# A change to a kernel

A Trainium2 kernel in Tile for eight cores. Each change is traced through the code before it is run; then its result is given, and at the end why.

## The inputs

From the reference program:

~~~python
D_MODEL = 1024
BATCH = 1
SEQ = 512
DEPTH = 2
GRID_W = 64
CTX_LEN = 256
Q_BLOCK = 128
ROPE_BASE = 10000.0
LN_EPS = 1e-6
MLA_HEADS = 6
MLA_NOPE = 64
MLA_ROPE = 32
MLA_V = 64
MLA_Q_RANK = 256
MLA_KV_RANK = 128
DIFF_HEADS = 4
DIFF_DIM = 48
DIFF_V = 2 * DIFF_DIM
HY_CH = 256
HY_ORDER = 2
HY_BANDS = 16
HY_EMB = 1 + 2 * HY_BANDS
HY_FILTER_HIDDEN = 64
HY_TARGET = 1e-2
HY_FAST_DECAY_PCT = 0.3
HY_SLOW_DECAY_PCT = 1.5
HY_MIN_RATE = -math.log(HY_TARGET) / HY_SLOW_DECAY_PCT
HY_MAX_RATE = -math.log(HY_TARGET) / HY_FAST_DECAY_PCT
D_FF = 4 * D_MODEL
N_MOD = 6
D_MIX = MLA_HEADS * MLA_V + DIFF_HEADS * DIFF_V + HY_CH
IN_MLA = MLA_Q_RANK + MLA_KV_RANK + MLA_ROPE
IN_DIFF = 2 * DIFF_HEADS * 2 * DIFF_DIM + DIFF_HEADS * DIFF_V
IN_HY = (HY_ORDER + 1) * HY_CH
D_IN = IN_MLA + IN_DIFF + IN_HY
kernel_name = 'hybrid_mla_diffattn_hyena_dit'
F32 = jnp.float32
~~~

The reference program's inputs, by name, type and shape, before any split over the cores:

~~~text
x: bfloat16 [1, 512, 1024]
c: bfloat16 [1, 1024]
ctx: bfloat16 [1, 256, 1024]
c_ctx: bfloat16 [1024]
w_mod: bfloat16 [2, 1024, 6144]
b_mod: bfloat16 [2, 6144]
w_in: bfloat16 [2, 1024, 2336]
mla_q_norm: bfloat16 [2, 256]
w_q_up: bfloat16 [2, 256, 576]
mla_kv_norm: bfloat16 [2, 128]
w_kv_up: bfloat16 [2, 128, 768]
diff_lambda: bfloat16 [2, 4, 48]
diff_subln: bfloat16 [2, 96]
hy_conv_w: bfloat16 [2, 3, 768]
hy_conv_b: bfloat16 [2, 768]
hy_fw1: bfloat16 [2, 33, 64]
hy_fb1: bfloat16 [2, 64]
hy_fw2: bfloat16 [2, 64, 64]
hy_fb2: bfloat16 [2, 64]
hy_fw3: bfloat16 [2, 64, 1024]
hy_fb3: bfloat16 [2, 1024]
hy_bias: bfloat16 [2, 2, 256]
w_out: bfloat16 [2, 1024, 1024]
b_out: bfloat16 [2, 1024]
ln1_g: bfloat16 [2, 1024]
ln1_b: bfloat16 [2, 1024]
w_ff1: bfloat16 [2, 1024, 4096]
b_ff1: bfloat16 [2, 4096]
w_ff2: bfloat16 [2, 4096, 1024]
b_ff2: bfloat16 [2, 1024]
ln2_g: bfloat16 [2, 1024]
ln2_b: bfloat16 [2, 1024]
~~~

## The kernel

This version passes the check below. Parts that the changes do not touch are left out, as marked.

~~~python
import math
import ml_dtypes
import numpy as np
import concourse.bass as bass
from concourse import mybir
BF = mybir.dt.bfloat16
F32 = mybir.dt.float32
AF = mybir.ActivationFunctionType
AL = mybir.AluOpType
AX = mybir.AxisListType
G8 = [list(range(8))]
ALPHA = 4.0 ** 0.25
EPS = 1e-6
CORES = ("core_a", "core_b", "hbm")
def input_shard_spec():
    return {
        "x": (None, CORES, None),
        "ctx": (None, CORES, None),
        "w_ff1": (None, None, CORES),
        "b_ff1": (None, CORES),
        "w_ff2": (None, CORES, None),
    }
def _bf(a):
    return np.ascontiguousarray(a.astype(np.float32)).astype(ml_dtypes.bfloat16)
def _dft(n):
    t = np.arange(n, dtype=np.float64)
    w = 2.0 * math.pi * (t + 0.5) / (2 * n)
    sh = np.outer(t + 0.5, w)
    un = np.outer(t, w)
    mats = np.stack([np.cos(sh), np.sin(sh), np.cos(un), np.sin(un)])
    return _bf(mats.reshape(4, n // 128, 128, n).transpose(2, 0, 1, 3))
def _tables():
    T = {}
# ... lines 34 to 36 left out
    for l in (512, 256):
        t = np.arange(l, dtype=np.float64)
        ang = (2 * math.pi / l) * t[:, None] * np.arange(1, 17)[None, :]
        emb.append(np.concatenate([(t / l)[:, None], np.cos(ang), np.sin(ang)], -1))
    e = np.concatenate(emb, 0).T
    parts = []
# ... lines 43 to 45 left out
    T["emb"] = np.ascontiguousarray(np.concatenate(parts, 0))
    lo = -math.log(1e-2) / 1.5
    hi = -math.log(1e-2) / 0.3
    rates = np.linspace(lo, hi, 256)
    win = []
    for l in (512, 256):
        t = np.arange(l, dtype=np.float64)
        w = np.exp(-(t / l)[:, None] * rates[None, :])
        wb = w.copy()
        wb[0] = 0.0
# ... lines 56 to 65 left out
    for base in (0, 64):
        for d in range(48):
            half, i, second = d // 24, (d % 24) % 12, (d % 24) >= 12
            ang = pos[half] * inv12[i]
            cs[base + d] = np.cos(ang)
            sn[base + d] = np.sin(ang)
# ... lines 72 to 81 left out
    for r in range(8):
        for tt in range(64):
            for half, p in enumerate((r, tt)):
                ang = p * inv8
                for s2 in range(2):
                    sl = slice(half * 16 + s2 * 8, half * 16 + s2 * 8 + 8)
                    m[tt, r, 0, sl] = np.cos(ang)
                    m[tt, r, 1, sl] = np.sin(ang) * (1.0 if s2 else -1.0)
    m = np.tile(m[:, :, :, None, :], (1, 1, 1, 7, 1)).reshape(96, 8, 448)
# ... lines 91 to 95 left out
def kernel(tc, ins, outs):
    nc = tc.nc
    V, S, P, T = nc.vector, nc.scalar, nc.gpsimd, nc.tensor
    tabs = {k: nc.inline_tensor(v, name="tab_" + k) for k, v in _tables().items()}
    pid = nc.sync.partition_id()
    with (
        tc.sbuf_pool(name="sb", bufs=1) as sb,
        tc.psum_pool(name="pa", bufs=8) as pa,
    ):
# ... lines 105 to 108 left out
        def psum(shape=(128, 512), dt=F32):
            return pa.tile(list(shape), dt, name=unit[0], tag="A")
        def psumb():
            return psum((128, 1024), BF)
        _n = [0]
        def st(shape, dt=BF, name=None, tag=None):
            _n[0] += 1
            nm = name or ("t%d" % _n[0])
            return sb.tile(list(shape), dt, name=nm, tag=tag or nm)
        def mm(out, lhsT, rhs, start, stop):
            lastmm[0] = T.matmul(out, lhsT=lhsT, rhs=rhs, start=start, stop=stop)
        lastmm = [None]
        def gated(load, ins=None):
            first[0] = (ins or lastmm[0]).ins
            load()
            first[0] = None
        first = [None]
        def dma(**kw):
            d = nc.sync.dma_start(**kw)
            if first[0] is not None:
                tc.add_manual_dep(d.ins, first[0].name, mybir.DependencyInfo(mybir.DependencyClass.Sync, mybir.DependencyReason.DATA), reason="paced load")
                first[0] = None
            return d
        def bc(ap, shape):
            return ap.to_broadcast(list(shape))
        XS, CS = slice(0, 64), slice(64, 96)
        SL = (XS, CS)
        TN = (64, 32)
        crow = st([16, 128], name="crow")
        dma(out=crow[0:8, :], in_=ins["c"][0].rearrange("(k p) -> k p", p=128))
        dma(out=crow[8:16, :], in_=ins["c_ctx"][:].rearrange("(k p) -> k p", p=128))
        ident = st([128, 128], name="ident")
        dma(out=ident[:], in_=tabs["ident"][:])
        xtok = st([96, 1024], name="xtok", tag="f_h1")
        dma(out=xtok[0:64, :], in_=ins["x"][0])
        wmv = [ins["w_mod"][l].rearrange("(k p) f -> p k f", p=128) for l in range(2)]
        def load_wm(l, lo, n, tag):
            t = st([128, 8, n], name="wm%d_%d" % (l, lo), tag=tag)
            dma(out=t[:], in_=wmv[l][:, :, bass.ds(pid * n + lo, n)])
            return t
        dma(out=xtok[64:96, :], in_=ins["ctx"][0])
        wmA0 = load_wm(0, 0, 256, "wmA")
        bmrow = st([96, 128], name="bmrow")
        dma(out=bmrow[:], in_=ins["b_mod"][:].rearrange("l (k p) -> (l k) p", p=128))
        emb = st([99, 768], name="emb", tag="hid")
        dma(out=emb[:], in_=tabs["emb"][:])
        fw1b = st([99, 2, 64], name="fw1b")
        for a in range(3):
            dma(out=fw1b[33 * a:33 * a + 33], in_=ins["hy_fw1"][:].rearrange("l k f -> k l f"))
        frow = st([2, 128], name="frow")
        dma(out=frow[0:1, :], in_=ins["hy_fb1"][:].rearrange("l f -> (l f)").unsqueeze(0))
        dma(out=frow[1:2, :], in_=ins["hy_fb2"][:].rearrange("l f -> (l f)").unsqueeze(0))
        W = [K() for _ in range(2)]
        def load_mla_in(l):
            w = W[l]
            w.win = ins["w_in"][l].rearrange("(k p) f -> p k f", p=128)
            w.mla = st([128, 8, 416], name="w_mla")
            dma(out=w.mla[:], in_=w.win[:, :, 0:416])
        def load_mla_up(l):
            w = W[l]
            w.qup = st([128, 2, 576], name="w_qup")
            dma(out=w.qup[:], in_=ins["w_q_up"][l].rearrange("(k p) f -> p k f", p=128))
            w.kvup = st([128, 768], name="w_kvup")
            dma(out=w.kvup[:], in_=ins["w_kv_up"][l])
        wsl = st([128, 8, 304], name="w_sl")
        P.memset(wsl[:, :, 48:64], 0.0)
        def load_sl_h(l):
            w = W[l]
            w.sl = wsl
            for j in range(3):
                dma(out=w.sl[:, :, 112 + 32 * j:144 + 32 * j], in_=w.win[:, :, bass.ds(pid * 32 + 1568 + 256 * j, 32)])
        def load_sl_d(l):
            w = W[l]
            dma(out=w.sl[:, :, 0:48], in_=w.win[:, :, bass.ds(pid * 48 + 416, 48)])
            dma(out=w.sl[:, :, 64:112], in_=w.win[:, :, bass.ds(pid * 48 + 800, 48)])
            dma(out=w.sl[:, :, 208:304], in_=w.win[:, :, bass.ds((pid // 2) * 96 + 1184, 96)])
        load_mla_in(0)
        fw2b = st([128, 64], name="fw2b")
        dma(out=fw2b[:], in_=ins["hy_fw2"][:].rearrange("l k f -> (l k) f"))
        hrow = st([10, 96], name="hrow")
        dma(out=hrow[0:6, :].rearrange("p (j c) -> p j c", j=3),
            in_=ins["hy_conv_w"][:].rearrange("l t (j c) -> (l t) j c", j=3)[:, :, bass.ds(pid * 32, 32)])
        dma(out=hrow[8:10, :].rearrange("p (j c) -> p j c", j=3),
            in_=ins["hy_conv_b"][:].rearrange("l (j c) -> l j c", j=3)[:, :, bass.ds(pid * 32, 32)])
        dma(out=hrow[6:8, :], in_=ins["diff_subln"][:])
        qrow = st([14, 128], name="qrow")
        dma(out=qrow[0:4, :], in_=ins["mla_q_norm"][:].rearrange("l (k p) -> (l k) p", p=128))
        dma(out=qrow[4:6, :], in_=ins["mla_kv_norm"][:])
        dma(out=qrow[6:14, :], in_=ins["b_ff1"][:].rearrange("l (k p) -> (l k) p", p=128))
        load_sl_h(0)
        fw3b = st([128, 4, 32], name="fw3b")
        win = st([128, 6, 2, 32], F32, name="win")
        f3v = ins["hy_fw3"][:].rearrange("l k (o c) -> (l k) o c", o=4)
        fb3b = st([1, 2, 4, 32], name="fb3b")
        hbb = st([1, 2, 2, 32], name="hbb")
        mrope = st([96, 2, 7, 32], name="mrope")
        dcos = st([112, 512], name="dcos")
        dsin = st([112, 512], name="dsin")
        dperm = st([112, 112], name="dperm")
        dik = st([112, 48], name="dik")
        X = K()
        def load_first():
            load_sl_d(0)
            load_mla_up(0)
            dma(out=fw3b[:], in_=f3v[:, :, bass.ds(pid * 32, 32)])
            dma(out=fb3b[:], in_=ins["hy_fb3"][:].rearrange("l (o c) -> l o c", o=4)[:, :, bass.ds(pid * 32, 32)].unsqueeze(0))
            dma(out=hbb[:], in_=ins["hy_bias"][:, :, bass.ds(pid * 32, 32)].unsqueeze(0))
            dma(out=win[:].rearrange("p t d c -> p t (d c)"), in_=tabs["win"][:, :, bass.ds(pid * 64, 64)])
            dma(out=dperm[:], in_=tabs["dperm"][:])
            dma(out=dcos[:], in_=tabs["dcos"][:])
            dma(out=dsin[:], in_=tabs["dsin"][:])
            dma(out=dik[:], in_=tabs["dik"][:])
            dma(out=mrope[:].rearrange("p a b c -> p (a b c)"), in_=tabs["mrope"][:, bass.ds(pid, 1), :].squeeze(1))
            load_dftu()
        def load_dftu():
            X.dftxu = st([128, 2, 4, 512], name="dftxu", tag="w_ff2")
            for a in range(2):
                dma(out=X.dftxu[:, a], in_=tabs["dftx"][:, 2 + a])
        def load_dft():
            X.dftx = st([128, 2, 4, 512], name="dftx")
            for a in range(2):
                dma(out=X.dftx[:, a], in_=tabs["dftx"][:, a])
            X.dftc = st([128, 4, 2, 256], name="dftc")
            dma(out=X.dftc[:], in_=tabs["dftc"][:])
        def load_mod():
            X.lamr = st([128, 2, 4, 48], name="lamr")
            dma(out=X.lamr[:], in_=ins["diff_lambda"][:].partition_broadcast(128))
            X.prow = st([96, 128], name="prow")
            for i, nm in enumerate(["b_out", "ln1_g", "ln1_b", "ln2_g", "ln2_b", "b_ff2"]):
                dma(out=X.prow[16 * i:16 * i + 16, :], in_=ins[nm][:].rearrange("l (k p) -> (l k) p", p=128))
            X.wmB0 = load_wm(0, 2048, 512, "wmB0")
        def load_mod1():
            X.wmA1 = load_wm(1, 0, 256, "wmA")
            X.wmB1 = load_wm(1, 2048, 512, "wmB1")
        def load_out(l):
            w = W[l]
            w.om = st([128, 3, 1024], name="w_om")
            w.od = st([96, 4, 1024], name="w_od")
            w.oh = st([128, 2, 1024], name="w_oh")
            dma(out=w.om[:], in_=ins["w_out"][l][0:384].rearrange("(k p) f -> p k f", p=128))
            for r in range(8):
                dma(out=w.oh[16 * r:16 * r + 16], in_=ins["w_out"][l][768 + 32 * r:800 + 32 * r].rearrange("(j c) f -> c j f", c=16))
            dma(out=w.od[:], in_=ins["w_out"][l][384:768].rearrange("(k p) f -> p k f", p=96))
        def load_ff1(l):
            w = W[l]
            w.ff1 = st([128, 8, 512], name="w_ff1")
            for a in range(2):
                dma(out=w.ff1[:, :, 256 * a:256 * a + 256], in_=ins["w_ff1"][l].rearrange("(k p) f -> p k f", p=128)[:, :, 256 * a:256 * a + 256])
        def load_ff2(l):
            w = W[l]
            w.ff2 = st([128, 4, 1024], name="w_ff2")
            for a in range(2):
                dma(out=w.ff2[:, :, 512 * a:512 * a + 512], in_=ins["w_ff2"][l].rearrange("(k p) f -> p k f", p=128)[:, :, 512 * a:512 * a + 512])
        avg = st([128, 128], name="avg")
        V.memset(avg[:], 1.0 / 1024)
        ones = st([128, 128], name="ones")
        V.memset(ones[:], 1.0)
        zer = st([128, 128], name="zer")
        V.memset(zer[:], 0.0)
        avg96 = st([96, 96], name="avg96")
        V.memset(avg96[:], 1.0 / 96)
        def transpose_to(dst, src, n_in):
            ps = psumb()
            cols = src.shape[1]
            T.transpose(ps[0:cols, 0:n_in], src, ident[0:n_in, 0:n_in])
            V.tensor_copy(out=dst, in_=ps[0:cols, 0:n_in])
        def gather(every, mine):
            with tc.collective(replica_groups=G8, shared_outs=[every], sems=1) as cc:
                inc = cc.remote_dma_broadcast_einops(every, mine, remote_sem=cc.sems[0], repeat="R p f -> S p R f")
                cc.wait_inc(cc.sems[0], inc, acquire=[every])
        def gather_tokens(own, j):
            t = st([128, 8, 8 * TN[j]], tag=("hallx", "hallc")[j])
            with tc.collective(replica_groups=G8, shared_outs=[t[:]], sems=1) as cc:
                inc = cc.remote_dma_broadcast_einops(t[:].rearrange("p k (r t) -> p k r t", r=8), own[:, :, SL[j]], remote_sem=cc.sems[0], repeat="R p k t -> S p k R t")
                cc.wait_inc(cc.sems[0], inc, acquire=[t[:]])
            return t
        sT = st([128, 2, 8], name="sT")
        ps = psumb()
        T.transpose(ps[:, 0:16], crow[:], ident[0:16, 0:16])
        ce = st([128, 16], F32, name="ce")
        S.activation(out=ce[:], in_=ps[:, 0:16], func=AF.Exp, scale=-1.0)
        V.tensor_scalar_add(ce[:], ce[:], 1.0)
        V.reciprocal(out=ce[:], in_=ce[:])
        V.tensor_tensor(out=sT[:].rearrange("p a b -> p (a b)"), in0=ps[:, 0:16], in1=ce[:], op=AL.mult)
        def modpart(wms, bufname):
            ps = psum()
            o = 0
            for wm in wms:
                for m in range(wm.shape[2] // 128):
                    for k in range(8):
                        mm(ps[:, o:o + 2], wm[:, k, 128 * m:128 * m + 128], sT[:, :, k], k == 0, k == 7)
                    o += 2
            mine = st([128, o], F32, name=bufname + "m")
            V.tensor_copy(out=mine[:], in_=ps[:, 0:o])
            every = st([128, 8, o], F32, name=bufname)
            gather(every[:], mine[:])
            return every
        MOD = [st([128, 48, 2], F32, name="MOD%d" % l) for l in range(2)]
        def modfin(l, every, off, lo, n):
            V.tensor_tensor(
                out=MOD[l][:, lo:lo + n, :].rearrange("p (r m) c -> p r m c", r=8),
                in0=every[:, :, off:off + n // 4].rearrange("p r (m c) -> p r m c", c=2),
                in1=bc(bm[:, 48 * l + lo:48 * l + lo + n].rearrange("p (r m) -> p r m", r=8).unsqueeze(3), [128, 8, n // 8, 2]), op=AL.add)
        def f32t(nm, j):
            return st([128, 8, TN[j]], F32, tag="%s%d" % (nm, j))
        def ln_norm(j, y, yb, in_psum=False, split=False):
            N = TN[j]
            yield
            ps = psum()
            for k in range(8):
                mm(ps[:, 0:2 * N], avg[:], yb[:, k].rearrange("p a t -> p (a t)"), k == 0, k == 7)
            msq = st([128, N], F32, tag="ln_msq%d" % j)
            S.activation(out=msq[:], in_=ps[:, 0:N], func=AF.Square)
            var = st([128, N], F32, tag="ln_var%d" % j)
            V.tensor_tensor(out=var[:], in0=ps[:, N:2 * N], in1=msq[:], op=AL.subtract)
            last = V.tensor_scalar(out=var[:], in0=var[:], scalar1=0.0, scalar2=EPS, op0=AL.max, op1=AL.add)
            S.activation(out=var[:], in_=var[:], func=AF.Ln)
            rs = st([128, N], F32, tag="ln_rs%d" % j)
            lnexp[0] = S.activation(out=rs[:], in_=var[:], func=AF.Exp, scale=-0.5)
            mu = ps[:, 0:N]
            if in_psum:
                mu = st([128, N], F32, tag="ln_mu%d" % j)[:]
                S.activation(out=mu, in_=ps[:, 0:N], func=AF.Copy)
            d = f32t("ln_d", j)
            with tc.issue_after(last.ins):
                if in_psum:
                    for a in range(2):
                        V.tensor_tensor(out=d[:, 4 * a:4 * a + 4], in0=y[a], in1=bc(mu.unsqueeze(1), [128, 4, N]), op=AL.subtract)
                else:
                    V.tensor_tensor(out=d[:], in0=y, in1=bc(mu.unsqueeze(1), [128, 8, N]), op=AL.subtract)
            if split:
                yield
            lnlast[0] = V.tensor_tensor(out=d[:], in0=d[:], in1=bc(rs[:].unsqueeze(1), [128, 8, N]), op=AL.mult)
            return d
        lnexp, lnlast = [None], [None]
        def affine(out, n, sc, bi, half=None):
            for k in range(8) if half is None else range(4 * half, 4 * half + 4):
                if k in (1, 5, 7):
                    alast[0] = S.activation(out=out[:, k], in_=n[:, k], func=AF.Identity, scale=sc(k), bias=bi(k))
                else:
                    vlast[0] = V.tensor_scalar(out=out[:, k], in0=n[:, k], scalar1=sc(k), scalar2=bi(k), op0=AL.mult, op1=AL.add)
        alast, vlast = [None], [None]
        def stat_rows(j, y, yb, a):
            sl = slice(4 * a, 4 * a + 4)
            S.activation(out=yb[:, sl, 1, :], in_=y, func=AF.Square)
            V.tensor_copy(out=yb[:, sl, 0, :], in_=y)
        def drain(g):
            while True:
                try:
                    next(g)
                except StopIteration as e:
                    return e.value
        def once(f):
            f()
            yield
        def loads(*fs):
            for f in fs:
                gated(f)
                yield
        def run(gens, order, keep=()):
            for nm in order.split():
                if nm in gens:
                    unit[0] = nm + "_"
                    try:
                        next(gens[nm])
                    except StopIteration:
                        del gens[nm]
            for nm in list(gens):
                if nm not in keep:
                    unit[0] = nm + "_"
                    drain(gens.pop(nm))
        xT = [f32t("xr_a", 0), f32t("xr_a", 1)]
        yb = [st([128, 8, 2, TN[j]], tag="yb%d" % j) for j in range(2)]
        pvs = []
        for j in range(2):
            ps = psumb()
            N = TN[j]
            for k in range(8):
                T.transpose(ps[:, N * k:N * k + N], xtok[SL[j], 128 * k:128 * k + 128], ident[SL[j], SL[j]])
            pvs.append(ps[:, 0:8 * N].rearrange("p (k t) -> p k t", k=8))
            S.activation(out=yb[j][:, :, 1, :], in_=pvs[j], func=AF.Square)
            V.tensor_copy(out=yb[j][:, :, 0, :], in_=pvs[j])
        for j in range(2):
            V.tensor_copy(out=xT[j][:], in_=pvs[j])
        lns = [ln_norm(j, xT[j][:], yb[j], split=True) for j in range(2)]
        for j in range(2):
            next(lns[j])
            next(lns[j])
            if j == 0:
                modA0 = modpart([wmA0], "modA0")
        nrm = [drain(g_) for g_ in lns]
        bm = st([128, 96], F32, name="bm")
        transpose_to(bm[:], bmrow[:], 96)
        modfin(0, modA0, 0, 0, 16)
        def modulate(l, j, n, hown, si):
            affine(hown[:, :, SL[j]], n, lambda k: W[l].S[:, si, k, j:j + 1], lambda k: MOD[l][:, 24 * si + k, j:j + 1])
        def prep_scale(l, si):
            w = W[l]
            if si == 0:
                w.S = st([128, 2, 8, 2], F32, name="S%d" % l)
            V.tensor_scalar_add(w.S[:, si], MOD[l][:, 24 * si + 8:24 * si + 16, :], 1.0)
        prep_scale(0, 0)
        hown = st([128, 8, 96], tag="hown")
        for j in range(2):
            modulate(0, j, nrm[j], hown, 0)
        gated(load_first, vlast[0])
        H = [st([128, 8, 512], tag="hallx"), st([128, 8, 256], tag="hallc")]
        with tc.collective(replica_groups=G8, shared_outs=[H[0][:], H[1][:]], sems=2) as cc:
            incs = [cc.remote_dma_broadcast_einops(H[j][:].rearrange("p k (r t) -> p k r t", r=8), hown[:, :, SL[j]], remote_sem=cc.sems[j], repeat="R p k t -> S p k R t") for j in range(2)]
            for j in range(2):
                cc.wait_inc(cc.sems[j], incs[j], acquire=[H[j][:]])
        ident32 = st([128, 128], F32, name="ident32")
        P.tensor_copy(out=ident32[:], in_=ident[:])
        I2P = 1.0 / (2 * math.pi)
        MAGIC = 12582912.0
        fcol = st([128, 2], F32, name="fcol")
        fsc = st([128, 2], F32, name="fsc")
        qcol = st([128, 14], F32, name="qcol")
        hcol = st([96, 10], F32, name="hcol")
        fw2 = st([128, 128], F32, name="fw2")
        P.memset(fw2[:], 0.0)
        for l in range(2):
            P.tensor_copy(out=fw2[64 * l:64 * l + 64, 64 * l:64 * l + 64], in_=fw2b[64 * l:64 * l + 64, :])
        SF = K()
        FS = ((0, 512), (512, 256))
        def sin_feats():
            transpose_to(fcol[:], frow[:], 2)
            V.tensor_scalar_mul(fsc[:], fcol[:], I2P)
            S.preload_act_table_set("trig_and_small")
            for stg in range(2):
                u = st([128, 768], F32, tag="ckt32")
                nn = st([128, 768], F32, tag="f_nn")
                h = st([128, 768], F32, name="f_h%d" % stg, tag=("f_h1" if stg else "ckt32"))
                for lo, n in FS:
                    sl = slice(lo, lo + n)
                    ps = psum()
                    if stg == 0:
                        mm(ps[:, 0:n], fw1b[:].rearrange("p a b -> p (a b)"), emb[:, sl], True, True)
                    else:
                        mm(ps[:, 0:n], fw2[:], SF.h[:, sl], True, True)
                    S.activation(out=u[:, sl], in_=ps[:, 0:n], func=AF.Identity, scale=I2P, bias=fsc[:, stg:stg + 1])
                    V.tensor_scalar(out=nn[:, sl], in0=u[:, sl], scalar1=MAGIC, scalar2=MAGIC, op0=AL.add, op1=AL.subtract)
                    V.tensor_tensor(out=nn[:, sl], in0=nn[:, sl], in1=u[:, sl], op=AL.subtract)
                if stg == 0:
                    transpose_to(hcol[:], hrow[:], 10)
                    transpose_to(qcol[:], qrow[:], 14)
                yield
                for lo, n in FS:
                    S.activation(out=h[:, lo:lo + n], in_=nn[:, lo:lo + n], func=AF.Sin, scale=-6.283185)
                SF.h = h
                if stg == 0:
                    yield
            S.preload_act_table_set("natural_log_exp_and_others")
        pcol = st([128, 6, 2, 8], F32, name="pcol")
        def prep_mla(l):
            w = W[l]
            w.q2n = st([128, 2, 6, 64], name="w_q2n")
            w.q2r = st([128, 2, 6, 32], name="w_q2r")
# ... lines 467 to 473 left out
            ps = psumb()
            kv = w.kv2[:].rearrange("p (h d) -> p h d", d=128)
            uk_in = st([128, 6, 64], name="uk_in")
            V.tensor_copy(out=uk_in[:], in_=kv[:, :, 0:64])
            for j in range(3):
                T.transpose(ps[:, 128 * j:128 * j + 128], uk_in[:, 2 * j:2 * j + 2, :].rearrange("p a b -> p (a b)"), ident[:])
            V.tensor_copy(out=w.uk[:].rearrange("p a b -> p (a b)"), in_=ps[:, 0:384])
        def prep_hy(l):
            w = W[l]
            li = 0.8 - 0.6 * math.exp(-0.3 * l)
            w.sub = st([96, 1], F32, name="w_sub%d" % l)
            V.tensor_scalar_mul(w.sub[:], hcol[:, 6 + l:7 + l], 1.0 - li)
        def prep_gates(l):
            w = W[l]
            M = MOD[l]
            w.b1 = qcol[:, 6 + 4 * l:10 + 4 * l]
            w.gb = []
            for gi, bi in ((2, 0), (5, 5)):
                g = M[:, 8 * gi:8 * gi + 8, :]
                gbias = st([128, 8, 2], F32, name="gbias%d_%d" % (l, gi))
                V.tensor_tensor(out=gbias[:], in0=g, in1=bc(pcol[:, bi, l, :].unsqueeze(2), [128, 8, 2]), op=AL.mult)
                w.gb.append((g, gbias))
        fw3 = st([128, 128], F32, name="fw3")
        ff3 = st([1, 2, 128], F32, name="ff3")
        def prep_first():
            prep_mla(0)
            yield
            V.tensor_copy(out=fw3[:], in_=fw3b[:].rearrange("p a b -> p (a b)"))
            V.tensor_copy(out=ff3[:].rearrange("p a b -> p (a b)"), in_=fb3b[:].rearrange("p a b c -> p (a b c)"))
            prep_hy(0)
        onef = st([1, 128], F32, name="onef")
        V.memset(onef[:], 1.0)
        on512 = st([1, 128], name="on512")
        V.memset(on512[:], 1.0 / 512)
        on256 = st([1, 128], name="on256")
        V.memset(on256[:], 1.0 / 256)
        def filters(l, nt, base, dft, inv, nm):
            kw = st([128, nt, 2, 2, 32], F32, tag="f_nn")
            for i in range(nt):
                ps = psum()
                mm(ps[:, 0:128], SF.h[64 * l:64 * l + 64, 128 * (base + i):128 * (base + i) + 128], fw3[64 * l:64 * l + 64, :], True, False)
                mm(ps[:, 0:128], onef[:], ff3[:, l, :], False, True)
                V.tensor_tensor(out=kw[:, i], in0=ps[:, 0:128].rearrange("p (o d c) -> p o d c", o=2, d=2),
                                in1=bc(win[:, base + i].unsqueeze(1), [128, 2, 2, 32]), op=AL.mult)
            yield
            ab = st([128, nt, 2, 2, 32], BF, tag="f_ab")
            S.activation(out=ab[:], in_=kw[:], func=AF.Abs)
            sm = st([128, nt, 2, 32], BF, tag="f_s")
            V.tensor_tensor(out=sm[:], in0=kw[:, :, :, 0, :], in1=kw[:, :, :, 1, :], op=AL.add)
            df = st([128, nt, 2, 32], BF, tag="f_d")
            V.tensor_tensor(out=df[:], in0=kw[:, :, :, 0, :], in1=kw[:, :, :, 1, :], op=AL.subtract)
            ps = psum()
            for i in range(nt):
                for d in range(2):
                    mm(ps[:, 0:64], ones[:], ab[:, i, :, d, :], i == 0 and d == 0, i == nt - 1 and d == 1)
            mm(ps[:, 64:128], (on512 if inv == 512 else on256)[:], hbb[:, l].rearrange("p a b -> p (a b)"), True, True)
            rn = st([128, 128], F32, tag="f_rn")
            V.tensor_copy(out=rn[:, 64:128], in_=ps[:, 64:128])
            V.tensor_scalar_mul(rn[:, 0:64], ps[:, 0:64], float(inv))
            V.reciprocal(out=rn[:, 0:64], in_=rn[:, 0:64])
            yield
            dft = dft() if callable(dft) else dft
            KR = st([128, nt, 2, 32], F32, name="KR" + nm)
            KS = st([128, nt, 2, 32], F32, name="KS" + nm)
            for mat, src, dst in ((0, sm, KR), (1, df, KS)):
                ps = psum()
                for f in range(nt):
                    for i in range(nt):
                        mm(ps[:, 64 * f:64 * f + 64], dft[:, mat, i, 128 * f:128 * f + 128], src[:, i].rearrange("p a b -> p (a b)"), i == 0, i == nt - 1)
                V.tensor_tensor(out=dst[:].rearrange("p f o c -> p f (o c)"), in0=ps[:, 0:64 * nt].rearrange("p (f c) -> p f c", c=64),
                                in1=bc(rn[:, 0:64].unsqueeze(1), [128, nt, 64]), op=AL.mult)
            V.tensor_tensor(out=KR[:].rearrange("p f o c -> p f (o c)"), in0=KR[:].rearrange("p f o c -> p f (o c)"),
                            in1=bc(rn[:, 64:128].unsqueeze(1), [128, nt, 64]), op=AL.add)
            KF[nm] = (KR, KS)
            yield
# ... lines 549 to 558 left out
        KF = {}
        def residual(l, gi, j, x):
            xb = f32t("xb", j)
            for k in range(8):
                V.tensor_scalar(out=xb[:, k], in0=x[:, k], scalar1=ALPHA, scalar2=W[l].gb[gi][1][:, k, j:j + 1], op0=AL.mult, op1=AL.add)
            return xb
        def mod_rest():
# ... lines 566 to 575 left out
            for ll in range(2):
                li = 0.8 - 0.6 * math.exp(-0.3 * ll)
                V.tensor_scalar(out=nlam[:, ll:ll + 1], in0=le[:, ll, 1:2], scalar1=le[:, ll, 0:1], scalar2=li, op0=AL.subtract, op1=AL.subtract)
            prep_gates(0)
# ... lines 580 to 582 left out
        R = K()
        R.xb0 = [None, None]
        def mod_next():
            modB1 = modpart([X.wmA1, X.wmB1], "modB1")
            yield
            modfin(1, modB1, 0, 0, 16)
            modfin(1, modB1, 4, 16, 32)
            prep_gates(1)
            prep_scale(1, 0)
            prep_scale(1, 1)
        nlam = st([128, 2], F32, name="nlam")
        R.hown = hown
        def layer(l, gens):
            w = W[l]
            ctxq = l == 0
            NT = 96 if ctxq else 64
            CL = (0, 1) if ctxq else (0,)
            w.io = K()
            def mla_pre(io):
                p1 = psum()
                for k in range(8):
                    mm(p1[0:96, 0:416], R.hown[:, k, :], w.mla[:, k, :], k == 0, k == 7)
                ssq = st([96, 2], F32, tag="m_ssq")
                junk = st([96, 256], BF, tag="m_junk")
# ... lines 607 to 666 left out
                yield
                for half in range(2):
                    pq = psum()
                    for i in range(3):
                        b0 = 64 * half
                        mm(pq[:, 96 * i:96 * i + 96], w.uk[b0:b0 + 64, i, :], qn[b0:b0 + 64, i, :], True, True)
                    pqv = pq[:, 0:288].rearrange("p (a b) -> p a b", b=96)
                    S.activation(out=qaf[:, 0:384].rearrange("p (h t) -> p h t", h=6)[:, half:6:2], in_=pqv[:, :, 0:64], func=AF.Copy)
                    if ctxq:
                        S.activation(out=qaf[:, 384:576].rearrange("p (h t) -> p h t", h=6)[:, half:6:2], in_=pqv[:, :, 64:96], func=AF.Copy)
                io.qaf, io.ckx = qaf, ckx
                yield
# ... lines 679 to 681 left out
            def hyena(nt, dft, nm, to, tn, tg):
# ... lines 683 to 700 left out
                for o in range(2):
                    yield
                    KR, KS = KF[nm]
# ... lines 704 to 768 left out
            def diff_v():
                for i0, i1, src in ((0, 2, 0), (2, 4, 0), (4, 6, 1)):
                    ps = psum()
                    for i in range(i0, i1):
                        c0 = 128 * (i - (4 if i0 == 4 else 0))
                        for k in range(8):
                            mm(ps[:, 96 * (i - i0):96 * (i - i0) + 96], H[src][:, k, c0:c0 + 128], w.sl[:, k, 208:304], k == 0, k == 7)
                    S.activation(out=vt[:, i0:i1].rearrange("p a b -> p (a b)"), in_=ps[:, 0:192], func=AF.Copy)
                    yield
# ... lines 778 to 835 left out
            def mla_att(io):
# ... lines 837 to 846 left out
                def scores(o_, lo, n, klo, kn):
                    mm(o_, qaf[:, lo:lo + n], ckx[:, klo:klo + kn], True, False)
                    mm(o_, qrf[:, lo:lo + n], krx[:, klo:klo + kn], False, True)
# ... lines 850 to 900 left out
                        mm(pz[:, 0:n], ones[:], pTm[:, i, lo:lo + n], a == 0, a == len(kts) - 1)
                    rz = st([128, 384], F32, tag="m_rz")
                    S.activation(out=rz[:, 0:n], in_=pz[:, 0:n], func=AF.Ln)
                    S.activation(out=rz[:, 0:n], in_=rz[:, 0:n], func=AF.Exp, scale=-1.0)
                    yield
                    po = psum()
                    for a, i in enumerate(kts):
                        mm(po[:, 0:n], ckt[:, i, :], pTm[:, i, lo:lo + n], a == 0, a == len(kts) - 1)
                    V.tensor_tensor(out=on[:, :, to:to + tn], in0=po[:, 0:n].rearrange("p (h t) -> p h t", h=6),
                                    in1=rz[:, 0:n].rearrange("p (h t) -> p h t", h=6), op=AL.mult)
                    yield
                ps = psum()
                for h in range(6):
                    b0 = 64 * (h % 2)
                    mm(ps[b0:b0 + 64, 96 * (h // 2):96 * (h // 2) + NT], w.kv2[:, 128 * h + 64:128 * h + 128], on[:, h, 0:NT], True, True)
                om = st([128, 3, 96], BF, tag="o_m")
                V.tensor_copy(out=om[:, :, 0:NT], in_=ps[:, 0:288].rearrange("p (a b) -> p a b", b=96)[:, :, 0:NT])
                io.om = om
                yield
            gens.update({"M": mla_pre(w.io), "Hx": hyena(4, lambda: X.dftx, "x%d" % l, 0, 64, "x"), "Q": diff_qk(), "V": diff_v(),
                         "D": diff_att(), "A": mla_att(w.io)})
            if ctxq:
                gens["Hc"] = hyena(2, lambda: X.dftc, "c0", 64, 32, "c")
                gens["Fx"] = filters(0, 4, 0, X.dftxu, 512, "x0")
                gens["Fc"] = filters(0, 2, 4, lambda: X.dftc[:, 2:4], 256, "c0")
                gens["F"] = filters(1, 4, 0, X.dftxu, 512, "x1")
                gens["G"] = mod_rest()
                gens["L"] = loads(load_dft, load_mod, lambda: load_out(0), lambda: load_ff1(0), lambda: load_ff2(0), load_mod1)
                gens["P"] = prep_first()
                gens["S"] = sin_feats()
                run(gens, "S M S Hx S Q S Hc Q M P L M Q V V V P Fx Fx Fx Fx Hx Q M Hc Fx M Fx Hx Q Fc Fc M Hx L Fc Q M Fc Hx Hc D A D A Hx Hc D A D A Hx Hc D A L "
                    "D A Hc D G A D Hc D A F D A F D F G D F D F D F D L A D A D A D D D D D L A A A A A L A A A A A")
            else:
                gens["L"] = loads(lambda: load_ff1(1), lambda: load_ff2(1))
                run(gens, "Hx Q E1 V Hx E1 V E1 Hx M M Q Hx V M Q Hx Q M Q Hx D M D Hx M D M D D D D L A D A D A D A D A D A D A A D A D D D A")
            om = w.io.om
            od = st([96, 4, 96], BF, tag="o_d")
            def diff_combine(j):
                N, tl = TN[j], SL[j]
                dd = st([96, 4, N], F32, tag="o_dd%d" % j)
                V.scalar_tensor_tensor(out=dd[:], in0=orecv[:, 1:8:2, tl], scalar=nlam[0:96, l:l + 1], in1=orecv[:, 0:8:2, tl], op0=AL.mult, op1=AL.add)
                dsq = st([96, 4, N], BF, tag="o_dsq%d" % j)
                S.activation(out=dsq[:], in_=dd[:], func=AF.Square)
                yield
                ps = psum()
                mm(ps[0:96, 0:4 * N], avg96[:], dsq[:].rearrange("p a b -> p (a b)"), True, True)
                rr = st([96, 4 * N], F32, tag="o_rr%d" % j)
                V.tensor_scalar_add(rr[:], ps[0:96, 0:4 * N], EPS)
                S.activation(out=rr[:], in_=rr[:], func=AF.Ln)
                S.activation(out=rr[:], in_=rr[:], func=AF.Exp, scale=-0.5)
                V.scalar_tensor_tensor(out=od[:, :, tl], in0=dd[:], scalar=w.sub[:, 0:1], in1=rr[:].rearrange("p (a b) -> p a b", a=4), op0=AL.mult, op1=AL.mult)
            def post_norm(j, y, yb, gi):
                n = yield from ln_norm(j, y, yb, gi == 1)
                x = f32t(("xr_b", "xr_a")[gi], j)
                yb = st([128, 8, 2, TN[j]], tag="yb%d" % j)
                for a in range(2):
                    affine(x, n, lambda k: pcol[:, 1 + 2 * gi, l, k:k + 1], lambda k: pcol[:, 2 + 2 * gi, l, k:k + 1], half=a)
                    stat_rows(j, x[:, 4 * a:4 * a + 4, :], yb, a)
                return x, yb
            h2 = st([128, 8, 96], tag="h2")
            hall2 = {}
            xbs = {}
            def out_proj(j):
                N, tl = TN[j], SL[j]
                xb = R.xb0[j]
                g = w.gb[0][0]
# ... lines 967 to 987 left out
                n2 = yield from ln_norm(j, x1[:], yb)
                modulate(l, j, n2, h2, 1)
                hall2[j] = gather_tokens(h2, j)
                xbs[j] = residual(l, 1, j, x1)
# ... lines 992 to 994 left out
            if l == 0:
                gens["N"] = mod_next()
                gens["B"] = once(lambda: prep_hy(1))
                run(gens, "C0 X0 C0 X0 X0 X0", keep=("X1", "C1", "N", "B"))
            else:
                run(gens, "C0 X0 C0 X0")
            hid = st([128, 4, 768], BF, tag="hid")
            fsegs = [(0, 512), (512, 256)]
            if l == 0:
                R.hown = st([128, 8, 96], tag="hown")
            ffp = {}
            def ffn_up(j):
                lo, n = fsegs[j]
                for m in range(4):
                    ps = psum()
                    for k in range(8):
                        mm(ps[:, 0:n], w.ff1[:, k, 128 * m:128 * m + 128], hall2[j][:, k, :], k == 0, k == 7)
                    rl = st([128, 512], BF, tag=("d_t1", "d_t2")[m % 2])
                    S.activation(out=rl[:, 0:n], in_=ps[:, 0:n], func=AF.Relu, bias=w.b1[:, m:m + 1])
                    V.tensor_tensor(out=hid[:, m, lo:lo + n], in0=rl[:, 0:n], in1=rl[:, 0:n], op=AL.mult)
                    yield
            def ffn_down(j):
                lo, n = fsegs[j]
                N = TN[j]
# ... lines 1019 to 1040 left out
            def ffn_end(j):
                N = TN[j]
# ... lines 1043 to 1054 left out
                if l == 0:
                    x2, yb = yield from post_norm(j, yv, yb, 1)
                    n2 = yield from ln_norm(j, x2[:], yb)
                    modulate(1, j, n2, R.hown, 0)
                    H[j] = gather_tokens(R.hown, j)
                    R.xb0[j] = residual(1, 0, j, x2)
                    yield
# ... lines 1062 to 1064 left out
            def finish(n1):
                xo = st([128, 8, 64], tag="h2")
                otok, oall = [], []
                for a in range(2):
                    affine(xo, n1, lambda k: pcol[:, 3, l, k:k + 1], lambda k: pcol[:, 4, l, k:k + 1], half=a)
                    ps = psumb()
                    for k in range(4):
# ... lines 1072 to 1085 left out
            if l == 0:
                gens["P"] = once(lambda: prep_mla(1))
                gens["L"] = loads(lambda: (load_mla_in(1), load_mla_up(1)), lambda: (load_sl_h(1), load_sl_d(1)), lambda: load_out(1))
                run(gens, "C1 X1 C1 N U0 X1 U0 X1 U0 X1 U0 L X1 W0 W0 W0 W0 N L W0 W0 W0 W0 E0 U1 B U1 U1 E0 U1 E0 W1 W1 W1 E0 W1 W1 L W1 W1 W1 E0 E1 P E0 E1", keep=("E1",))
            else:
                run(gens, "U0 U0 U0 U0 U0 W0 W0 W0 W0 W0 W0 W0 W0 W0 E0")
            return gens
        layer(1, layer(0, {}))
        pe_order.__exit__(None, None, None)
~~~

## The check

Each version is built for the chip and then run in the instruction-level simulator with its race detector on. The run must end, and the outputs must be finite and agree with the reference within bounds. A version can fail by a data race, a semaphore race, a deadlock, NaN or inf, wrong values, a read of memory that it has not written, or a refusal by the build. The simulator fills memory that was never written with NaN and refuses most reads of bytes that still belong to an earlier tile. Tile gives a tile its slot at its first write; tiles of one tag take their slots in the order in which the code first writes them, while other ready work may be reordered; a deadlock over slots is found when the kernel is built.

## Change 1, to the kernel above

~~~diff
--- before.py
+++ after.py
@@ -182,20 +182,21 @@
             dma(out=w.sl[:, :, 0:48], in_=w.win[:, :, bass.ds(pid * 48 + 416, 48)])
             dma(out=w.sl[:, :, 64:112], in_=w.win[:, :, bass.ds(pid * 48 + 800, 48)])
             dma(out=w.sl[:, :, 208:304], in_=w.win[:, :, bass.ds((pid // 2) * 96 + 1184, 96)])
-        load_mla_in(0)
         fw2b = st([128, 64], name="fw2b")
-        dma(out=fw2b[:], in_=ins["hy_fw2"][:].rearrange("l k f -> (l k) f"))
         hrow = st([10, 96], name="hrow")
-        dma(out=hrow[0:6, :].rearrange("p (j c) -> p j c", j=3),
-            in_=ins["hy_conv_w"][:].rearrange("l t (j c) -> (l t) j c", j=3)[:, :, bass.ds(pid * 32, 32)])
-        dma(out=hrow[8:10, :].rearrange("p (j c) -> p j c", j=3),
-            in_=ins["hy_conv_b"][:].rearrange("l (j c) -> l j c", j=3)[:, :, bass.ds(pid * 32, 32)])
-        dma(out=hrow[6:8, :], in_=ins["diff_subln"][:])
         qrow = st([14, 128], name="qrow")
-        dma(out=qrow[0:4, :], in_=ins["mla_q_norm"][:].rearrange("l (k p) -> (l k) p", p=128))
-        dma(out=qrow[4:6, :], in_=ins["mla_kv_norm"][:])
-        dma(out=qrow[6:14, :], in_=ins["b_ff1"][:].rearrange("l (k p) -> (l k) p", p=128))
-        load_sl_h(0)
+        def load_second():
+            load_mla_in(0)
+            dma(out=fw2b[:], in_=ins["hy_fw2"][:].rearrange("l k f -> (l k) f"))
+            dma(out=hrow[0:6, :].rearrange("p (j c) -> p j c", j=3),
+                in_=ins["hy_conv_w"][:].rearrange("l t (j c) -> (l t) j c", j=3)[:, :, bass.ds(pid * 32, 32)])
+            dma(out=hrow[8:10, :].rearrange("p (j c) -> p j c", j=3),
+                in_=ins["hy_conv_b"][:].rearrange("l (j c) -> l j c", j=3)[:, :, bass.ds(pid * 32, 32)])
+            dma(out=hrow[6:8, :], in_=ins["diff_subln"][:])
+            dma(out=qrow[0:4, :], in_=ins["mla_q_norm"][:].rearrange("l (k p) -> (l k) p", p=128))
+            dma(out=qrow[4:6, :], in_=ins["mla_kv_norm"][:])
+            dma(out=qrow[6:14, :], in_=ins["b_ff1"][:].rearrange("l (k p) -> (l k) p", p=128))
+            load_sl_h(0)
         fw3b = st([128, 4, 32], name="fw3b")
         win = st([128, 6, 2, 32], F32, name="win")
         f3v = ins["hy_fw3"][:].rearrange("l k (o c) -> (l k) o c", o=4)
@@ -265,6 +266,12 @@
         V.memset(ones[:], 1.0)
         zer = st([128, 128], name="zer")
         V.memset(zer[:], 0.0)
+        onef = st([1, 128], F32, name="onef")
+        V.memset(onef[:], 1.0)
+        on512 = st([1, 128], name="on512")
+        V.memset(on512[:], 1.0 / 512)
+        on256 = st([1, 128], name="on256")
+        V.memset(on256[:], 1.0 / 256)
         avg96 = st([96, 96], name="avg96")
         V.memset(avg96[:], 1.0 / 96)
         def transpose_to(dst, src, n_in):
@@ -290,6 +297,7 @@
         V.tensor_scalar_add(ce[:], ce[:], 1.0)
         V.reciprocal(out=ce[:], in_=ce[:])
         V.tensor_tensor(out=sT[:].rearrange("p a b -> p (a b)"), in0=ps[:, 0:16], in1=ce[:], op=AL.mult)
+        mcopy = [None]
         def modpart(wms, bufname):
             ps = psum()
             o = 0
@@ -299,7 +307,7 @@
                         mm(ps[:, o:o + 2], wm[:, k, 128 * m:128 * m + 128], sT[:, :, k], k == 0, k == 7)
                     o += 2
             mine = st([128, o], F32, name=bufname + "m")
-            V.tensor_copy(out=mine[:], in_=ps[:, 0:o])
+            mcopy[0] = V.tensor_copy(out=mine[:], in_=ps[:, 0:o])
             every = st([128, 8, o], F32, name=bufname)
             gather(every[:], mine[:])
             return every
@@ -330,6 +338,8 @@
                 mu = st([128, N], F32, tag="ln_mu%d" % j)[:]
                 S.activation(out=mu, in_=ps[:, 0:N], func=AF.Copy)
             d = f32t("ln_d", j)
+            if split:
+                yield
             with tc.issue_after(last.ins):
                 if in_psum:
                     for a in range(2):
@@ -341,9 +351,9 @@
             lnlast[0] = V.tensor_tensor(out=d[:], in0=d[:], in1=bc(rs[:].unsqueeze(1), [128, 8, N]), op=AL.mult)
             return d
         lnexp, lnlast = [None], [None]
-        def affine(out, n, sc, bi, half=None):
+        def affine(out, n, sc, bi, half=None, onact=(1, 5, 7)):
             for k in range(8) if half is None else range(4 * half, 4 * half + 4):
-                if k in (1, 5, 7):
+                if k in onact:
                     alast[0] = S.activation(out=out[:, k], in_=n[:, k], func=AF.Identity, scale=sc(k), bias=bi(k))
                 else:
                     vlast[0] = V.tensor_scalar(out=out[:, k], in0=n[:, k], scalar1=sc(k), scalar2=bi(k), op0=AL.mult, op1=AL.add)
@@ -396,12 +406,19 @@
             next(lns[j])
             if j == 0:
                 modA0 = modpart([wmA0], "modA0")
+                gated(load_second, mcopy[0])
+            next(lns[j])
         nrm = [drain(g_) for g_ in lns]
         bm = st([128, 96], F32, name="bm")
         transpose_to(bm[:], bmrow[:], 96)
+        I2P = 1.0 / (2 * math.pi)
+        fcol = st([128, 2], F32, name="fcol")
+        fsc = st([128, 2], F32, name="fsc")
+        transpose_to(fcol[:], frow[:], 2)
+        V.tensor_scalar_mul(fsc[:], fcol[:], I2P)
         modfin(0, modA0, 0, 0, 16)
-        def modulate(l, j, n, hown, si):
-            affine(hown[:, :, SL[j]], n, lambda k: W[l].S[:, si, k, j:j + 1], lambda k: MOD[l][:, 24 * si + k, j:j + 1])
+        def modulate(l, j, n, hown, si, **kw):
+            affine(hown[:, :, SL[j]], n, lambda k: W[l].S[:, si, k, j:j + 1], lambda k: MOD[l][:, 24 * si + k, j:j + 1], **kw)
         def prep_scale(l, si):
             w = W[l]
             if si == 0:
@@ -410,7 +427,7 @@
         prep_scale(0, 0)
         hown = st([128, 8, 96], tag="hown")
         for j in range(2):
-            modulate(0, j, nrm[j], hown, 0)
+            modulate(0, j, nrm[j], hown, 0, onact=((1, 5, 7), ())[j])
         gated(load_first, vlast[0])
         H = [st([128, 8, 512], tag="hallx"), st([128, 8, 256], tag="hallc")]
         with tc.collective(replica_groups=G8, shared_outs=[H[0][:], H[1][:]], sems=2) as cc:
@@ -419,10 +436,7 @@
                 cc.wait_inc(cc.sems[j], incs[j], acquire=[H[j][:]])
         ident32 = st([128, 128], F32, name="ident32")
         P.tensor_copy(out=ident32[:], in_=ident[:])
-        I2P = 1.0 / (2 * math.pi)
         MAGIC = 12582912.0
-        fcol = st([128, 2], F32, name="fcol")
-        fsc = st([128, 2], F32, name="fsc")
         qcol = st([128, 14], F32, name="qcol")
         hcol = st([96, 10], F32, name="hcol")
         fw2 = st([128, 128], F32, name="fw2")
@@ -432,8 +446,6 @@
         SF = K()
         FS = ((0, 512), (512, 256))
         def sin_feats():
-            transpose_to(fcol[:], frow[:], 2)
-            V.tensor_scalar_mul(fsc[:], fcol[:], I2P)
             S.preload_act_table_set("trig_and_small")
             for stg in range(2):
                 u = st([128, 768], F32, tag="ckt32")
@@ -501,12 +513,6 @@
             V.tensor_copy(out=fw3[:], in_=fw3b[:].rearrange("p a b -> p (a b)"))
             V.tensor_copy(out=ff3[:].rearrange("p a b -> p (a b)"), in_=fb3b[:].rearrange("p a b c -> p (a b c)"))
             prep_hy(0)
-        onef = st([1, 128], F32, name="onef")
-        V.memset(onef[:], 1.0)
-        on512 = st([1, 128], name="on512")
-        V.memset(on512[:], 1.0 / 512)
-        on256 = st([1, 128], name="on256")
-        V.memset(on256[:], 1.0 / 256)
         def filters(l, nt, base, dft, inv, nm):
             kw = st([128, nt, 2, 2, 32], F32, tag="f_nn")
             for i in range(nt):
@@ -928,7 +934,7 @@
                 gens["L"] = loads(load_dft, load_mod, lambda: load_out(0), lambda: load_ff1(0), lambda: load_ff2(0), load_mod1)
                 gens["P"] = prep_first()
                 gens["S"] = sin_feats()
-                run(gens, "S M S Hx S Q S Hc Q M P L M Q V V V P Fx Fx Fx Fx Hx Q M Hc Fx M Fx Hx Q Fc Fc M Hx L Fc Q M Fc Hx Hc D A D A Hx Hc D A D A Hx Hc D A L "
+                run(gens, "S M S Hx S Q S Hc Q L V V V M P M Q Fx P Fx Fx Fx Hx Q M Hc Fx M Fx Hx Q Fc Fc M Hx L Fc Q M Fc Hx Hc D A D A Hx Hc D A D A Hx Hc D A L "
                     "D A Hc D G A D Hc D A F D A F D F G D F D F D F D L A D A D A D D D D D L A A A A A L A A A A A")
             else:
                 gens["L"] = loads(lambda: load_ff1(1), lambda: load_ff2(1))
~~~

### Trace

1. Hunks in order.
 - Loads of `w_mla`, `fw2b`, `hrow`, `qrow` and the hyena columns of `wsl` move into `load_second`; the tiles `fw2b`, `hrow`, `qrow` are still named outside.
 - `onef`, `on512`, `on256` and their memsets move ahead of `avg96`.
 - `mcopy` keeps the copy of `modpart`.
 - `ln_norm` gets one more `yield` under `split`, ahead of the subtract that reads `mu` in PSUM.
 - `affine` and `modulate` take `onact`.
 - The first loop calls `gated(load_second, mcopy[0])` and a third `next(lns[j])`.
 - `I2P`, `fcol` and `fsc` move to the place after `bm`, and their transpose and scaling leave `sin_feats` for it.
 - `modulate` with `j=1` uses `onact=()`.
 - The order string of layer 0 moves `L`, `V V V`, the second `P` and the first `Fx`.

2. `load_second`. The name is defined before the loop that calls it. Who needs its effects? `load_sl_d(0)` reads `w.win` and `w.sl`, which `load_mla_in` and `load_sl_h` set. `load_second` runs at `j == 0` of the LN loop; `gated(load_first, vlast[0])` comes after `hown`, so both attributes exist. `fw2b` is first read by `P.tensor_copy(out=fw2[...])`, after the collective; `hrow` and `qrow` are read in `sin_feats`. All these reads are traced after the loads, so Tile orders them. `dma` consumes `first[0]` at the first transfer, and `gated` clears it. `mcopy[0]` is assigned inside `modpart`, called one line above, so `.ins` is there.

3. Could the gate form a cycle? `mcopy[0]` needs matmuls on `wmA0` and `sT`, whose loads stand earlier on the sync queue. Nothing in those chains depends on `load_second`. No wait turns back on itself.

4. Yields in `ln_norm`. By hand for `split=True`: the first `next` stops at the top `yield`; the second runs statistics, `var`, `rs`, names `d`, and stops at the new `yield`; the third enters `issue_after(last.ins)`, subtracts, and stops at the old `yield`. `drain` then multiplies and returns `d`. Three `next` calls per `j` are in the loop, so neither generator ends early. The `with` block contains no `yield`, so no context stays open.

5. PSUM across the new pause. `mu = ps[:, 0:N]` stays live while `modpart` takes another tile of tag `A`. Tiles near this point: two transposes, LN 0, mod, LN 1, at most five or so of 8 slots, each one bank. The LN tile is released after its subtract, which reads nothing in a later tile of the tag. No slot cycle arises.

6. `onact=()` makes all eight `k` of `j=1` run as `V.tensor_scalar` from F32 SBUF with `[128,1]` scalars into bf16 SBUF, the same operands already used for `k=0`. `out` and `vlast` are both written. Legal.

7. `fcol` and `fsc`. `frow` is loaded near the top and `ident` as well. `transpose_to(fcol[:], frow[:], 2)` writes all `[128,2]`; `fsc` follows it on VectorE with a traced dependency. `sin_feats` reads only `fsc`, later. `I2P` is a Python name bound before any use. The memset tiles moved up are written sooner than before, so their readers in `filters` are served.

8. Order string, layer 0. Old: `... Q M P L M Q V V V P Fx Fx Fx Fx`. New: `... Q L V V V M P M Q Fx P Fx Fx Fx`. `L` first runs `load_dft`, which sets `X.dftx` and `X.dftc` and loads them. `V` reads `w.sl[:, :, 208:304]`, loaded by `load_sl_d` in `load_first`; that is earlier. Has the order of `P` and `Fx` changed, though? In the old string both `P` stand before any `Fx`; in the new one a single `P` does.

9. Run `prep_first` by hand. Its first `next` performs `prep_mla(0)` and stops at `yield`. Only its second `next` performs `V.tensor_copy(out=fw3[:], in_=fw3b[:]...)`, `V.tensor_copy(out=ff3[:]..., in_=fb3b[:]...)` and `prep_hy(0)`. `prep_mla` is a plain call, also wrapped in `once` for layer 1, so it does not supply a pause of its own.

10. Run `filters(0, 4, 0, X.dftxu, 512, "x0")` by hand for its first `next`. There is no `yield` before the loop. Trip `i=0`: `mm(ps[:, 0:128], SF.h[0:64, 0:128], fw3[0:64, :], True, False)` and `mm(ps[:, 0:128], onef[:], ff3[:, 0, :], False, True)`, then the multiply by `win[:, 0]` into `kw[:, 0]`. Trips 1 and 2 repeat with columns 128 and 256; trip 3 uses columns 384 to 511. All eight matmuls are traced before the first `yield`, so in the first `Fx`.

11. Does anything else write `fw3` or `ff3` before? `fw3 = st([128, 128], F32, name="fw3")` and `ff3 = st([1, 2, 128], ...)` only name tiles with tags of their own. `load_first` fills `fw3b` and `fb3b`, the bf16 staging tiles, not these. The printed writes are the two copies in `prep_first`, and there is no memset. Part of `prep_mla` is left out; its printed lines deal with MLA weights, and the two copies fill the whole tiles after it, so no guess about the unseen part is used. Could Tile reorder the copies ahead? Dependencies follow traced access order: a read traced before a write gets no RAW edge to it; the later copy could only be held behind the read. So nothing closes the question: the first `Fx` reads `fw3` and `ff3` with no write before it, on all eight cores. Even their slots are given only at that later first write.

12. What would follow if the read went through? NaN fill would enter `ps`, `kw`, then `KR` and `KS`. That is downstream of the unwritten read, so it ranks second. `SF.h` itself is complete, four `S` steps stand before. Later filters (`Fc`, `F`) come after the second `P` and are served.

13. Weighing: the load move, the additional yield, `onact` and the moved `fcol` all close. The order string puts the first `Fx` between the two `P` steps, so `fw3` and `ff3` are read before their copies, certain on every schedule. The forecast is a failure as a read of memory never written, found either when the tiles are traced or in the simulator.

Verdict before the run: it reads memory that it has not written, or goes out of bounds (chance of passing: 4 in 100).

### Result

The version read memory that it had not written, or went out of bounds.

~~~text
concourse.bass_interp.WorkerFailure: Worker process crashed during simulation: 1 (exit code 1), 2 (exit code 1), 3 (exit code 1), 4 (exit code 1), 5 (exit code 1), 6 (exit code 1), 7 (exit code 1), 8 (exit code 1)
Worker 1 raised RuntimeError: Attempt to read data for sbuf tensor fw3_335 (id: 68) accessed memory that's uninitialized
(The other workers' errors are in this exception's `raised`, and on stderr.)
~~~

## Trying a fix

Steps 9 to 11 found this fault: `fw3_335` in the message is `fw3`, read by the matmul of the first `Fx` before the second `P` copies it, and `ff3` shares the slip. All eight workers crashed; only Worker 1's error is printed. A repair must put both `P` steps ahead of `Fx`.

~~~diff
--- before.py
+++ after.py
@@ -935,5 +935,5 @@
                 gens["P"] = prep_first()
                 gens["S"] = sin_feats()
-                run(gens, "S M S Hx S Q S Hc Q L V V V M P M Q Fx P Fx Fx Fx Hx Q M Hc Fx M Fx Hx Q Fc Fc M Hx L Fc Q M Fc Hx Hc D A D A Hx Hc D A D A Hx Hc D A L "
+                run(gens, "S M S Hx S Q S Hc Q L V V V M P M Q P Fx Fx Fx Fx Hx Q M Hc Fx M Fx Hx Q Fc Fc M Hx L Fc Q M Fc Hx Hc D A D A Hx Hc D A D A Hx Hc D A L "
                     "D A Hc D G A D Hc D A F D A F D F G D F D F D F D L A D A D A D D D D D L A A A A A L A A A A A")
             else:
~~~

The second `P` now fills `fw3` and `ff3` whole before any step of `filters` is traced, so Tile makes the matmuls wait for the copies. The string keeps its counts: two `P` and the same number of `Fx`. The earlier `L` and `V` steps and the paced loads stay. The remaining risk is that the first fault hid another, such as a dependence inside left-out lines, which looks unlikely. Chance of passing: 89 in 100.

The patched version passed the check.

The run confirms that `fw3` and `ff3` are written before `filters` reads them; the patched version was not run on a chip. It cures the fault and gives up only the first `Fx` ahead of the second `P`; the loads, the pause and `onact` stay, none of them tested alone. "A repair must put both `P` steps ahead of `Fx`" is too strong: both copies could move ahead of the `yield` in `prep_first`.

## Why change 1 failed

The deciding rule is Tile's: dependencies follow the order in which accesses are traced, so a read traced before the write gets no dependency on it. What protected these lines in the starting kernel was its order string, which runs both `P` steps before any `Fx`. A chip would be harmed too (not run): TensorE would multiply whatever bytes that slot held, giving wrong `KR` and `KS` for `x0`.

The trace in hindsight. Steps 9 and 10 decided it, and their recounts hold. A claim in step 11 is false.

The message settles what step 13 left open, "either when the tiles are traced or in the simulator": the simulator raised it. The NaN path of step 12 was never reached, and the patched version does not have it. The clearances of gates and slots in steps 3 and 5 fit with a build that finished and with the patched version passing. Step 11 says that no guess about the left-out part of `prep_mla` is used, which is false: that part runs in the first `P`, ahead of the first `Fx`, so the argument needs it not to write `fw3` or `ff3`. The message confirms this for `fw3`.

To carry over. When a string of step names is reordered, run each generator up to its `yield` and check that the step which writes a tile, not merely an earlier step of the same generator, stands before the first step that reads it.
